# A change to a kernel

A Trainium2 kernel in raw Bass. Each change is traced through the code before it is run; then its result is given, and at the end why.

## The inputs

From the reference program:

~~~python
D_MODEL = 1024
BATCH = 1
SEQ = 512
DEPTH = 1
DEC_BATCH = 8
DEC_SEQ = 4
PAST_LEN = 4096
PAGE_SIZE = 128
D_MIX = D_MODEL
D_CONV = D_MIX // 2
CONV_GROUPS = 8
CONV_W = 3
D_MLSTM = D_MIX - D_CONV
MLSTM_HEADS = 4
MLSTM_DH = D_MLSTM // MLSTM_HEADS
MLSTM_CHUNK = 64
D_IN = 3 * D_CONV + 4 * D_MLSTM + 2 * MLSTM_HEADS
PEER_HEADS = 8
PEER_NKEYS = 128
PEER_NEXP = PEER_NKEYS * PEER_NKEYS
PEER_DKEY = 256
PEER_DHALF = PEER_DKEY // 2
PEER_TOPK = 16
PEER_BLOCK = 256
EPS = 1e-6
kernel_name = "hybrid_conv_mlstm_peer_adaln_step"
_drawn_inputs = setup_inputs
def setup_inputs(seed: int = 0) -> dict:
    key = jax.random.key(seed)
    ks = jax.random.split(key, 32)
    nrm = jax.random.normal
    f32 = jnp.float32
    D = D_MODEL
    return {
        "x_prompt": nrm(ks[0], (BATCH, SEQ, D), f32),
        "x_sample": nrm(ks[1], (DEC_BATCH, DEC_SEQ, D), f32),
        "c_prompt": nrm(ks[2], (BATCH, D), f32),
        "c_sample": nrm(ks[3], (DEC_BATCH, D), f32),
        "state_conv": 0.5 * nrm(ks[4], (DEPTH, DEC_BATCH, CONV_W - 1, D_CONV), f32),
        "state_mlstm_C": 0.1 * nrm(ks[5], (DEPTH, DEC_BATCH, MLSTM_HEADS, MLSTM_DH, MLSTM_DH), f32),
        "state_mlstm_n": 0.1 * nrm(ks[6], (DEPTH, DEC_BATCH, MLSTM_HEADS, MLSTM_DH), f32),
        "state_mlstm_m": 0.5 * nrm(ks[7], (DEPTH, DEC_BATCH, MLSTM_HEADS), f32),
        "w_mod": 0.5 * D ** -0.5 * nrm(ks[8], (DEPTH, D, 6 * D), f32),
        "b_mod": 0.02 * nrm(ks[9], (DEPTH, 6 * D), f32),
        "g_mix": 1.0 + 0.02 * nrm(ks[10], (DEPTH, D), f32),
        "w_in": D ** -0.5 * nrm(ks[11], (DEPTH, D, D_IN), f32),
        "w_conv": CONV_W ** -0.5 * nrm(ks[12], (DEPTH, CONV_W, D_CONV), f32),
        "b_i": 0.1 * nrm(ks[13], (DEPTH, MLSTM_HEADS), f32),
        "b_f": jnp.linspace(3.0, 6.0, MLSTM_HEADS, dtype=f32)[None, :] + 0.1 * nrm(ks[14], (DEPTH, MLSTM_HEADS), f32),
        "g_conv": 1.0 + 0.02 * nrm(ks[15], (DEPTH, D_CONV), f32),
        "g_mlstm": 1.0 + 0.02 * nrm(ks[16], (DEPTH, D_MLSTM), f32),
        "w_out": D_MIX ** -0.5 * nrm(ks[17], (DEPTH, D_MIX, D), f32),
        "g_ffn": 1.0 + 0.02 * nrm(ks[18], (DEPTH, D), f32),
        "w_pq": D ** -0.5 * nrm(ks[19], (DEPTH, D, PEER_HEADS * PEER_DKEY), f32),
        "sub_keys": PEER_DHALF ** -0.5 * nrm(ks[20], (DEPTH, 2, PEER_HEADS, PEER_NKEYS, PEER_DHALF), f32),
        "u_tab": D ** -0.5 * nrm(ks[21], (DEPTH, PEER_NEXP, D), f32),
        "v_tab": nrm(ks[22], (DEPTH, PEER_NEXP, D), f32),
        "g_final": 1.0 + 0.02 * nrm(ks[23], (D,), f32),
    }
def setup_inputs(seed=0):
    import zlib
    import numpy as np
    out = dict(_drawn_inputs(seed))
    spreads = {}
    factors = {'g_conv': 50.509, 'g_mlstm': 50.652, 'g_final': 25.113, 'g_ffn': 14.475}
    for name, (base, spread) in spreads.items():
        noise = np.random.default_rng([zlib.crc32(name.encode()), seed]).standard_normal(out[name].shape)
        drawn = base * np.exp(spread * noise) if base else spread * noise
        out[name] = __import__('jax').numpy.asarray(drawn.astype(out[name].dtype))
    for name, factor in factors.items():
        out[name] = (out[name] * factor).astype(out[name].dtype)
    return out
~~~

## The kernel

This version passes the check below. Parts that the changes do not touch are left out, as marked.

~~~python
from contextlib import ExitStack
import concourse.bass as bass
from concourse import mybir
F32 = mybir.dt.float32
F32R = mybir.dt.float32r
U32 = mybir.dt.uint32
ALU = mybir.AluOpType
ACT = mybir.ActivationFunctionType
AXX = mybir.AxisListType.X
P = 128
D = 1024
KT = D // P
TP = 512
NB, NL = 8, 4
TS = NB * NL
T = TP + TS
HF = T // 2
NH = 4
DH = 128
DC = 512
CT = DC // P
NSEQ = 1 + NB
# ... lines 23 to 26 left out
NMA, NMS, NMOD = 8, 20, 24
PAIR_AFTER = {n: NMA + i for i, n in enumerate((1, 2, 3, 5, 6, 7, 9, 10, 11, 13, 14, 15))}
NQ, NC, NOUT, NPQ = 16, 12, KT, HP
U_CONV = 1 + NQ
U_OUT = U_CONV + NC
U_PQ = U_OUT + NOUT
NU = U_PQ + NPQ
RAW = 6
TABS = 4
GR = 32 + NH
# ... lines 37 to 41 left out
for _name, _n in (("g_mix", KT), ("g_ffn", KT), ("g_final", KT), ("g_conv", CT), ("g_mlstm", NH),
                  ("w_conv", 3 * CT), ("b_mod", 6 * KT)):
# ... lines 44 to 60 left out
UG = 6
NIT = 2 * P
L2_DOTS = 10
# ... lines 64 to 78 stand in the diff
AT_UNIT = {i: p for p, (kind, i, u) in enumerate(STREAM) if kind == "unit"}
N_YT = NCH + 121
S_YX = 122
# ... lines 82 to 96 left out
def build(nc, a, o):
    with ExitStack() as ctx:
        base, top = 17408, 229344
        ctx.enter_context(nc.sbuf_tensor("arena", [P, (top - 16512) // 4 - 8], F32))
        def at(name, shape, offset, dt=F32):
            n = 4
            for s in shape[1:]:
                n *= s
            assert base <= offset and offset + n <= top and offset % 32 == 0, (name, offset, n)
            return nc.alloc_sbuf_tensor_at(name, shape, dt, offset=offset)
        pos = [base]
        def keep(name, shape, dt=F32):
# ... lines 109 to 111 left out
            t = at(name, shape, pos[0], dt)
            pos[0] += -(-n // 32) * 32
            return t
        xT = keep("xT", [P, KT, T])
        mod = keep("mod", [P, 6 * KT, NSEQ])
        amod = keep("amod", [P, 2, KT, NSEQ])
# ... lines 118 to 123 left out
        bmask = keep("bmask", [TS, NB])
        sel = keep("sel", [NH, NH, P])
        eps = keep("eps", [P, 1])
        idle = keep("idle", [P, 2])
# ... lines 128 to 133 stand in the diff
        R0 = pos[0]
        MIX_AT = R0
        RAW_AT = R0 + 23392
# ... lines 137 to 142 left out
        TAIL = C_AT + 17408 + 8224 + 768
# ... lines 144 to 155 left out
        xc = at("xc", [P, CT, T], C_AT)
        bg = at("bg", [P, CT, T], C_AT + 8704)
        up = at("up", [P, CT, 2 + TP], C_AT + 17408)
        us = at("us", [P, CT, NB, 2 + NL], C_AT + 17408 + 8224)
# ... lines 160 to 171 left out
        bselr = at("bselr", [GR, NH, P], TAIL + 6 * 2176 + 256 + 2048, F32R)
        cp = at("cp", [P, CT, 2], WS_AT + 16384)
        cs = at("cs", [P, CT, NB, 2], WS_AT + 16384 + 32)
        grp = at("grp", [GR, T], TAIL + 2176)
        erow = at("erow", [GR, T], TAIL + 2 * 2176)
        drow = at("drow", [GR, T], TAIL + 3 * 2176)
        grHi = at("grHi", [GR, T], C_AT + 17408 + 2 * 2176, F32R)
        grLo = at("grLo", [GR, T], C_AT + 17408 + 3 * 2176, F32R)
# ... lines 180 to 188 left out
        ktok = mix("ktok", [P, NH + 1, DH])
        vtok = mix("vtok", [P, NH + 1, DH])
        vw = mix("vw", [P, NH, DH + 1])
        er = mix("er", [P, EW + TS])
        vsw = mix("vsw", [TS, DH])
        vsm = mix("vsm", [TS, NB, DH])
        csb = mix("csb", [P, NB, DH])
        cst = mix("cst", [P, NH, DH])
        wsm = mix("wsm", [TS, NB])
        npo = mix("npo", [P, NH])
        n0 = mix("n0", [P, NH, NB])
        at_ = TAIL + 6 * 2176 + 256
        wib = at("wib", [P, NH, TS + NB], at_)
# ... lines 202 to 204 left out
        nso = at("nso", [P, NH, NB], at_ + 1824)
        bsel = at("bsel", [8, CT, P], MIX_AT)
        c2 = at("c2", [P, KT, 2 * NSEQ], MIX_AT + 2048, F32R)
# ... lines 208 to 213 stand in the diff
        sc = at("sc", [P, NST, HP, NKEY], Z_AT)
        qT = at("qT", [P, 2, T], Z_AT + 40960)
# ... lines 216 to 264 left out
        ps = ctx.enter_context(nc.psum_tensor("ps", [P, 8, 512], F32))
        def pair(n):
            s = 0 if U_CONV <= n < U_OUT else 2 * (n % 2)
# ... lines 268 to 277 left out
            return (0, 1, 6, 7)[n % 4]
        def sem(name):
# ... lines 280 to 286 stand in the diff
        s_sq = sem("square_ready")
        s_ssq = sem("square_added")
# ... lines 289 to 292 left out
        s_modr = sem("mod_rows_ready")
# ... lines 294 to 305 left out
        s_ev = sem("projection_evacuated")
# ... lines 307 to 326 left out
        s_den = sem("denominator_done")
        s_drow = sem("denominator_rows_ready")
# ... lines 329 to 335 left out
        s_hm = sem("head_output_ready")
        s_vw = sem("weighted_values_ready")
        s_stp = sem("state_product_done")
        s_stc = sem("state_ready")
# ... lines 340 to 343 left out
        s_y = sem("mixer_normed")
# ... lines 345 to 379 left out
        s_dch = sem("vector_chain")
# ... lines 381 to 385 left out
            def link(ins):
                n[0] += 1
                ins.then_inc(s, 1)
                eng.wait_ge(s, n[0])
# ... lines 390 to 396 left out
        def over(ap, n):
            return ap.unsqueeze(len(ap.shape)).broadcast_to(list(ap.shape) + [n])
        block = ctx.enter_context(nc.Block())
# ... lines 400 to 405 stand in the diff
                    if kind == "unit":
                        sp.wait_ge(s_wlo, i + 1)
                    elif NMA <= i < NMS:
                        sp.wait_ge(s_mlo, 2 * (i - NMA) + u + 1)
                    else:
                        sp.wait_ge(s_modp, i + 1)
# ... lines 412 to 419 stand in the diff
            sp.dma_start(n0[:], a["n0"]).then_inc(s_n0, 16)
# ... lines 421 to 427 stand in the diff
                sp.wait_ge(s_stc, h + 1)
                sp.dma_start(o["C_s"][:, h], csb[:]).then_inc(s_out, 16)
                if h + 1 < NH:
                    sp.wait_ge(s_out, 16 * (h + 1))
                    sp.dma_start(csb[:], a["C0"][:, h + 1]).then_inc(s_c0, 16)
            sp.dma_start(o["C_p"], cst[:]).then_inc(s_out, 16)
            sp.dma_start(o["n_p"], npo[:]).then_inc(s_out, 16)
            sp.dma_start(o["n_s"], nso[:]).then_inc(s_out, 16)
            sp.dma_start(o["m"], mout).then_inc(s_out, 16)
            sp.wait_ge(s_convout, 1)
            sp.dma_start(o["conv_p"], cp[:]).then_inc(s_out, 16)
            sp.dma_start(o["conv_s"], cs[:]).then_inc(s_out, 16)
            for q in range(p, AT_UNIT[U_PQ]):
                load(q)
            sp.wait_ge(s_gbc, CT + NH)
            sp.dma_start(keys[:], a["keys"]).then_inc(s_key, 16)
            for q in range(AT_UNIT[U_PQ], len(STREAM)):
                load(q)
            def table(n):
                if n >= TABS:
                    sp.wait_ge(s_tlo, n - TABS + 1)
                sp.dma_start(tab[:, n % TABS], a["tab"][n].rearrange("p (k e) -> p k e", k=KT)).then_inc(s_tab[n % TABS], 16)
            def gelu_back(c):
                if c >= 4:
                    sp.wait_ge(s_gcp, c - 3)
                sp.dma_start(gin[:, c % 4], ga_dram[c]).then_inc(s_gin[c % 4], 16)
            def gates_back(q):
                if q >= 2:
                    sp.wait_ge(s_alo, 4 * (q - 1))
                sp.dma_start(gt[:, q % 2], gt_dram[q].rearrange("p b (c t) -> p b c t", c=4)).then_inc(s_gt[q % 2], 16)
            sp.wait_ge(s_out, 160)
            for n in range(NCH - 4):
                table(n)
            sp.wait_ge(s_gst2, 16 * (NTB + 1))
            for b in range(2):
                sp.wait_ge(s_gas[b], 16 * 8)
# ... lines 464 to 471 left out
            for b in range(2):
                sp.wait_ge(s_gas[b], 16 * 65)
# ... lines 474 to 482 left out
            for k in range(KT):
                sp.wait_ge(s_yo, k + 1)
                sp.dma_start(o["y"][:, k], yo[:, k]).then_inc(s_out, 16)
            sp.wait_ge(s_out, 16 * (10 + KT))
        @block.gpsimd
        def _(pool):
# ... lines 489 to 497 left out
            link(pool.affine_select(out=bsel[:], in_=bsel[:], compare_op=ALU.is_ge, fill=0.0, base=0,
                                    pattern=[[P, CT], [1, P]], channel_multiplier=-64))
            pool.affine_select(out=bsel[:], in_=bsel[:], compare_op=ALU.is_ge, fill=0.0, base=63,
                               pattern=[[-P, CT], [-1, P]], channel_multiplier=64)
            pool.affine_select(out=ident[:], in_=ident[:], compare_op=ALU.not_equal, fill=1.0, base=0,
                               pattern=[[-1, P]], channel_multiplier=1)
            for q in range(2):
                link(pool.affine_select(out=id2[:], in_=id2[:], compare_op=ALU.not_equal, fill=1.0, base=-q * NSEQ,
                                        pattern=[[-1, NSEQ]], channel_multiplier=1))
# ... lines 507 to 510 left out
            link(pool.affine_select(out=bmask[:], in_=bmask[:], compare_op=ALU.is_ge, fill=0.0, base=0,
                                    pattern=[[-NL, NB]], channel_multiplier=1))
            pool.affine_select(out=bmask[:], in_=bmask[:], compare_op=ALU.is_ge, fill=0.0, base=NL - 1,
                               pattern=[[NL, NB]], channel_multiplier=-1)
            link(pool.affine_select(out=smask[:], in_=smask[:], compare_op=ALU.is_ge, fill=0.0, base=0,
                                    pattern=[[-NL, NB], [0, NL]], channel_multiplier=1))
            pool.affine_select(out=smask[:], in_=smask[:], compare_op=ALU.is_ge, fill=0.0, base=0,
                               pattern=[[1, TS]], channel_multiplier=-1).then_inc(s_const, 1)
            for p, (kind, i, u) in enumerate(STREAM):
                if kind == "unit":
# ... lines 521 to 523 left out
                elif NMA <= i < NMS:
                    pool.wait_ge(s_mhi, 2 * (i - NMA) + u + 1)
                    if i > NMA:
# ... lines 527 to 544 left out
        def _(pe):
            mm = nc.tensor.matmul
            def square_sum(r):
                pe.wait_ge(s_ssq, KT * (r + 1))
                for h in range(2):
                    last = mm(ps[:, 4 + h, 0:HF], ones[:], rs[:, h * HF:(h + 1) * HF], start=True, stop=True)
                last.then_inc(s_nrm, 1)
            def unit(n, free, made=None):
                pe.wait_ge(s_wlo, n + 1)
                if free:
                    pe.wait_ge(s_ev, free)
                for k in range(KT):
# ... lines 557 to 559 left out
                    for w, x, first, end in ((lo, hHi, k == 0, False), (hi, hHi, False, False),
                                             (hi, hLo, False, k == KT - 1)):
                        for h in range(2):
                            last = mm(pair(n)[:, h], w, x[:, k, h * HF:(h + 1) * HF], start=first, stop=end)
                last.then_inc(s_pj, 1)
# ... lines 565 to 577 stand in the diff
                for k in range(KT):
                    last = mm(ps[0:NSEQ, mod_bank(m), 0:2 * P], cT[:, k, :], raw[:, p:p + 2, k, :], start=(k == 0), stop=(k == KT - 1))
                last.then_inc(s_modp, 1)
            def mod_rows_split(m):
                pe.wait_ge(s_mlo, 2 * (m - NMA + 1))
                pe.wait_ge(s_modr, m - 1)
                for k in range(KT):
                    for w in (mLo, mHi[:, m % 2]):
                        last = mm(ps[0:2 * NSEQ, mod_bank(m), 0:2 * P], c2[:, k, :], w[:, :, k, :],
                                  start=(k == 0 and w is mLo), stop=(k == KT - 1 and w is not mLo))
                last.then_inc(s_modp, 1)
            def mod_columns(m):
                bank, c = (6 if m < NMA // 2 else 2, 18 * (m % 4)) if m < NMA else (7, 18 * (m - (NMA if m < NMS else NMS)))
                pe.wait_ge(s_modr, m + 1)
                for u in range(2):
                    if NMA <= m < NMS:
# ... lines 594 to 600 stand in the diff
            pe.wait_ge(s_silu, 1)
            for m in range(NMA):
# ... lines 603 to 609 stand in the diff
            pe.wait_ge(s_c2, 1)
            for n in range(1, U_CONV):
                unit(n, max(n - 1, 0))
                m = PAIR_AFTER.get(n - 1)
                if m is not None:
                    mod_columns(m)
                m = PAIR_AFTER.get(n)
                if m is not None:
                    mod_rows_split(m)
                if n == 13:
                    pe.wait_ge(s_rows, 1)
                    pe.wait_ge(s_rowx, 1)
                    for h in range(NH):
                        mm(ps[:, 6, 40 * h:40 * h + TS + NB], sel[:, h, :], small[:, 10:50], start=True, stop=True)
                    for w, src in enumerate((row_r, row_li)):
                        for i in range(NH + 1):
                            m = P if i < NH else TS
                            c = 160 + (w * (NH + 1) + i) * NH
                            last = nc.tensor.transpose(ps[0:m, 6, c:c + NH], src[0:NH, i * P:i * P + m], ident[0:NH, 0:NH])
                    last.then_inc(s_col, 1)
# ... lines 630 to 635 stand in the diff
                    for q in range(2):
                        last = mm(ps[0:GR, q, 0:HF], fsel[:, src, :], sq[:, slot, q * HF:(q + 1) * HF],
                                  start=(slot == 0), stop=(slot == 1))
                last.then_inc(s_gst, 1)
            for h in range(NH):
                if h == 0:
                    pe.wait_ge(s_ev, U_CONV)
                    pe.wait_ge(s_colc, 1)
                else:
                    pe.wait_ge(s_stc, h)
# ... lines 646 to 650 left out
                mm(ps[:, 6, :], sel[:, h, :], row_m[:, 0:TP], start=True, stop=True)
                mm(ps[:, 5, 320:320 + TS], sel[:, h, :], row_m[:, TP:T], start=True, stop=True).then_inc(s_bc, 1)
                conv_unit(AFTER_T[h])
                pe.wait_ge(s_tokc, h + 1)
                pe.wait_ge(s_er, h + 1)
                for i, (b, c) in enumerate(((3, 0), (4, 0), (5, 0), (4, 384))):
                    mm(ps[:, b, c:c + TP - i * P], zk[:, h, i * P:(i + 1) * P], zq[:, h, i * P:TP], start=True, stop=True)
                mm(ps[0:TS, 5, 256:256 + TS], zk[:, h, TP:T], zq[:, h, TP:T], start=True, stop=True).then_inc(s_sp, 1)
                if h:
                    pe.wait_ge(s_ev, AFTER_T[h] + 1)
# ... lines 661 to 666 stand in the diff
                       start=(i == 0), stop=(i == NH - 1))
                pe.wait_ge(s_c0, 16 * (h + 1))
                pe.wait_ge(s_qn, 1)
                for b in range(NB):
                    mm(ps[:, 2, 256 + b * NL:256 + (b + 1) * NL], csb[:, b, :], qwi[:, h, b * NL:(b + 1) * NL],
                       start=(b == 0), stop=False)
                mm(ps[:, 2, 256:256 + TS], vtok[0:TS, NH, :], er[0:TS, EW:EW + TS], start=False, stop=True).then_inc(s_num, 1)
                if h == 0:
                    pe.wait_ge(s_mods, 1)
                for i in range(NH):
                    mm(ps[0:GR, 7, i * P:TP], dsel[:, h, :], er[:, EOFF[i]:EOFF[i] + TP - i * P],
                       start=(h == 0 and i == 0), stop=(h == NH - 1 and i == NH - 1))
# ... lines 679 to 697 stand in the diff
                rows = slice(0, 8) if i < CT else slice(32, GR)
                for x in (grHi, grLo):
                    for h in range(2):
                        last = mm(bcast_pair(i)[:, h], bselr[rows, i % 4, :], x[rows, h * HF:(h + 1) * HF],
                                  start=(x is grHi), stop=(x is grLo))
# ... lines 703 to 716 stand in the diff
                unit(n, n - 1, 2 * KT if j == 0 else None)
            def key_scores(j):
                pe.wait_ge(s_ev, U_PQ + j + 1)
# ... lines 720 to 724 left out
                for i, t0 in enumerate(STILES):
                    last = mm(ps[:, b + i // 4, i % 4 * P:(i % 4 + 1) * P], qT[:, j % 2, t0:t0 + P], keys[:, j, :],
# ... lines 727 to 736 left out
            for k in range(KT):
                for x in (hHi, hLo):
                    last = mm(h_rows[:, k * P:(k + 1) * P], x[:, k, TD:T], identR[:], start=(x is hHi), stop=(x is hLo))
            last.then_inc(s_hr, 1)
            def product(n, hi_in, lo_in, bank):
                pe.wait_ge(s_tlo, n + 1)
                for k in range(KT):
                    hi, lo = tHi[:, n % SPL, k, :], tLo[:, n % SPL, k, :]
                    for w, x, first, end in ((lo, hi_in, k == 0, False), (hi, hi_in, False, False),
                                             (hi, lo_in, False, k == KT - 1)):
                        last = mm(ps[:, bank, 0:TD], w, x[:, k, 0:TD], start=first, stop=end)
                last.then_inc(s_prod, 1)
            def gate_product(st):
# ... lines 750 to 752 left out
                for t in range(STEP_TOK):
                    out = ps[:, 4 + t // 4, t % 4 * P:(t % 4 + 1) * P]
                    last = mm(out, oh2[:, st % 2, t, :], w1[:, st % 2, t, :], start=True, stop=True)
# ... lines 756 to 782 left out
        def _(act):
            link = linker(act, s_ach)
            f = nc.scalar.activation
            def square(r, k):
                if r:
                    act.wait_ge(s_x1, KT * (r - 1) + k + 1)
                if k >= 2 or r:
                    act.wait_ge(s_ssq, KT * r + k - 1)
                f(sq[:, k % 2], xT[:, k], ACT.Square).then_inc(s_sq, 1)
# ... lines 792 to 794 left out
            def hi_part(n):
                if n >= NU:
                    return
                p = AT_UNIT[n]
                act.wait_ge(s_raw[p % RAW], 16 * (p // RAW + 1))
                if n >= 2:
                    act.wait_ge(s_pj, n - 1)
                nc.scalar.copy(wHi[:, n % 2], raw[:, p % RAW]).then_inc(s_whi, 1)
# ... lines 803 to 805 left out
            def h_hi(r, k):
                act.wait_ge(s_xn, KT * r + k + 1)
                f(hHi[:, k, 0:TP], hf[:, k, 0:TP], ACT.Identity, bias=mod[:, 3 * r * KT + k, 0:1]).then_inc(s_hhi, 1)
            def evacuate(n, out, func=ACT.Identity, scale=1.0):
                act.wait_ge(s_pj, n + 1)
                f(out.rearrange("p (h t) -> p h t", h=2), pair(n), func, scale=scale).then_inc(s_ev, 1)
            act.sem_inc(s_gelu, 2)
            act.wait_ge(s_cond, 16)
# ... lines 814 to 823 stand in the diff
                    return
                if m >= NMA + 2:
                    act.wait_ge(s_modp, m - 1)
                for u in range(2):
# ... lines 828 to 852 stand in the diff
            for n in range(1, U_CONV):
                kind, i = (n - 1) // 4, (n - 1) % 4
# ... lines 855 to 862 stand in the diff
                    f(row_t[:], row_t[:], ACT.Ln, bias=1.0).then_inc(s_rowe, 1)
                if n == 9:
# ... lines 865 to 868 left out
                if n == 14:
                    act.wait_ge(s_col, 1)
                    f(wib[:].rearrange("p h c -> p (h c)"), ps[:, 6, 0:NH * (TS + NB)], ACT.Identity)
                    rows = ps[:, 6, 160:200].rearrange("p (w i h) -> p w i h", w=2, h=NH)
                    f(rcol[:, :, 0:NH, :], rows[:, :, 0:NH, :], ACT.Identity)
                    f(rcol[0:TS, :, NH, :], rows[0:TS, :, NH, :], ACT.Identity).then_inc(s_colc, 1)
            def conv_out(n):
                if n is None:
                    return
                i, kind = (n - U_CONV) // 3, (n - U_CONV) % 3
                if kind == 1:
# ... lines 880 to 882 left out
                    f(us[:, i, :, 2:2 + NL], ps[:, 1, TP - HF:HF].rearrange("p (b l) -> p b l", l=NL),
                      ACT.Identity).then_inc(s_ev, 1)
                else:
                    evacuate(n, (xc if kind == 0 else bg)[:, i])
                hi_part(n + 2)
            def group_squares(i):
# ... lines 889 to 892 left out
                act.wait_ge(s_hm, i + 1)
                f(sq[:, 1], zq[:, i], ACT.Square).then_inc(s_gsq, 1)
            for h in range(NH):
                act.wait_ge(s_tok, h + 1)
                if h:
                    act.wait_ge(s_stp, h)
                f(ktok[:, 0:NH, :], ps[:, 3, :].rearrange("p (i d) -> p i d", i=NH), ACT.Identity)
                f(vtok[:, 0:NH, :], ps[:, 4, :].rearrange("p (i d) -> p i d", i=NH), ACT.Identity)
                f(ktok[0:TS, NH, :], ps[0:TS, 2, 0:P], ACT.Identity)
# ... lines 902 to 906 left out
                f(er[0:TS, EW:EW + TS], er[0:TS, EW:EW + TS], ACT.Exp, scale=-1.0).then_inc(s_ex, 1)
                conv_out(AFTER_T[h])
# ... lines 909 to 914 stand in the diff
            f(drow[32:GR], drow[32:GR], ACT.Square, scale=EPS ** 0.5).then_inc(s_dsq, 1)
            act.wait_ge(s_gsum, 1)
# ... lines 917 to 919 left out
            for k in range(KT):
                act.wait_ge(s_y, k + 1)
                nc.scalar.copy(hHi[:, k], (xc if k < CT else zq)[:, k % 4]).then_inc(s_hhi, 1)
            for n in range(U_OUT, U_PQ):
                k = n - U_OUT
# ... lines 925 to 944 stand in the diff
            def gelu_copy(c):
                act.wait_ge(s_gin[c % 4], 16 * (c // 4 + 1))
# ... lines 947 to 958 left out
            for j in range(HP):
                evacuate(U_PQ + j, qT[:, j % 2])
                hi_part(U_PQ + j + 2)
# ... lines 962 to 1013 left out
            for k in range(KT):
                square(2, k)
            rms(2)
        @block.vector
        def _(v):
            link = linker(v, s_dch)
            tt, tsc, stt = nc.vector.tensor_tensor, nc.vector.tensor_scalar, nc.vector.scalar_tensor_tensor
            def add_square(r, k):
# ... lines 1022 to 1024 left out
                else:
                    v.wait_ge(s_ssq, KT * r + k)
                    tt(rs[:], rs[:], sq[:, k % 2], ALU.add).then_inc(s_ssq, 1)
            def sample_mod(r, func, m):
                hs = smp(hf[:, :, TP:T])
                return tt(hs, hs, over(m, NL), func)
            def norm_tile(r, k):
                stt(hf[:, k, 0:TP], xT[:, k, 0:TP], amod[:, r, k, 0:1], rs[:, 0:TP], ALU.mult, ALU.mult).then_inc(s_xn, 1)
            def lo_tile(r, k):
                v.wait_ge(s_hhi, (2 * KT if r else 0) + k + 1)
                stt(hLo[:, k, 0:TP], hf[:, k, 0:TP], mod[:, 3 * r * KT + k, 0:1], hHi[:, k, 0:TP].bitcast(F32),
                    ALU.add, ALU.subtract).then_inc(s_hlo, 1)
            def make_h(r):
                v.wait_ge(s_rms, r + 1)
                link(nc.vector.reciprocal(rs[:], rs[:]))
                link(tt(hf[:, :, TP:T], xT[:, :, TP:T], rs[:, TP:T].unsqueeze(1).broadcast_to([P, KT, TS]), ALU.mult))
                if r == 0:
                    v.wait_ge(s_modt, NMA // 2)
                    mod_part(KT, 2 * KT, 6, 0)
                    link(stt(amod[:, 0], mod[:, KT:2 * KT], 1.0, over(span("g_mix"), NSEQ), ALU.add, ALU.mult))
                link(sample_mod(r, ALU.mult, amod[:, r, :, 1:NSEQ]))
                if r == 0:
                    for k in range(KT):
                        norm_tile(r, k)
                    v.wait_ge(s_modt, NMA)
                    mod_part(0, KT, 2, 0)
                sample_mod(r, ALU.add, mod[:, 3 * r * KT:(3 * r + 1) * KT, 1:NSEQ]).then_inc(s_smp, 1)
# ... lines 1052 to 1060 left out
            def mod_part(k0, k1, bank, c):
                link(tt(mod[:, k0:k1], ps[:, bank, c:c + (k1 - k0) * NSEQ].rearrange("p (k s) -> p k s", s=NSEQ),
                        over(vec[:, VEC["b_mod"][0] + k0:VEC["b_mod"][0] + k1], NSEQ), ALU.add))
# ... lines 1064 to 1066 left out
            for i in range(CT):
                for q in range(2):
                    nc.vector.memset(fsel[64 * q:64 * q + 64, i, 2 * i + q:2 * i + q + 1], 1.0 / 64)
            for h in range(NH):
                nc.vector.memset(fsel[:, CT + h, 32 + h:33 + h], 1.0 / DH)
# ... lines 1072 to 1074 left out
            nc.vector.tensor_copy(bselr[32:GR], sel[:])
            link(nc.vector.tensor_copy(bselr[0:8], bsel[:]))
            v.wait_ge(s_silu, 1)
# ... lines 1078 to 1087 stand in the diff
            v.wait_ge(s_ev, 1)
            link(nc.vector.tensor_copy(row_lf[:], row_li[32:32 + NH, :]))
            tsc(row_li[0:NH], row_li[0:NH], gbias[:, 0:1], None, ALU.add)
            link(tsc(row_lf[:], row_lf[:], gbias[:, 1:2], None, ALU.add))
# ... lines 1092 to 1094 left out
            link(nc.vector.tensor_tensor_scan(row_b[:], row_z, row_lf[:], 0.0, ALU.mult, ALU.add))
# ... lines 1096 to 1101 left out
            link(nc.vector.tensor_tensor_scan(row_m[:], row_z, row_t[:], 0.0, ALU.add, ALU.max))
# ... lines 1103 to 1105 left out
            link(tt(row_t[:], row_b[:], row_m[:], ALU.add))
            nc.vector.tensor_copy(mout[:, 0:1], row_t[:, TP - 1:TP])
            nc.vector.tensor_copy(mout[:, 1:NSEQ], row_t[:, TP:T].rearrange("p (b l) -> p b l", l=NL)[:, :, NL - 1])
            tsc(row_li[0:NH, 0:TP], row_r[:, 0:TP], row_m[:, TP - 1:TP], None, ALU.subtract)
            tt(row_li[0:NH, TP:T].rearrange("p (b l) -> p b l", l=NL), rsm, over(ml, NL), ALU.subtract)
            tt(wold, m0, ml, ALU.subtract)
            tt(wi.rearrange("p (b l) -> p b l", l=NL), over(m0, NL), ms, ALU.subtract).then_inc(s_rows, 1)
            gv = grp[:].rearrange("p (h t) -> p h t", h=2)
            v.wait_ge(s_rowx, 1)
            nc.vector.memset(drow[:], 0.0)
            nc.vector.tensor_copy(erow[32:GR], row_t[:])
            link(nc.vector.memset(grp[:], EPS))
            link(nc.vector.memset(grp[32:GR], 0.0))
            v.wait_ge(s_n0, 16)
            v.wait_ge(s_colc, 1)
            link(tt(qwi[:], zq[:, :, TP:T], wib[:, :, 0:TS], ALU.mult))
            tt(smp(qn[:]), smp(qwi[:]), over(n0[:], NL), ALU.mult).then_inc(s_qn, 1)
            v.wait_ge(s_modt, NMS)
            mod_part(2 * KT, 5 * KT, 7, 0)
            nc.vector.memset(up[:, :, 0:2], 0.0)
            link(stt(amod[:, 1], mod[:, 4 * KT:5 * KT], 1.0, over(span("g_ffn"), NSEQ), ALU.add, ALU.mult))
            v.sem_inc(s_mods, 1)
            def conv(i):
                v.wait_ge(s_ev, U_CONV + 3 * (i + 1))
                if i == 0:
                    v.wait_ge(s_state, 16)
                yp, ys = xc[:, i, 0:TP], xc[:, i, TP:T].rearrange("p (b l) -> p b l", l=NL)
                tt(up[:, i, 2:2 + TP], up[:, i, 2:2 + TP], yp, ALU.mult)
                link(tt(us[:, i, :, 2:2 + NL], us[:, i, :, 2:2 + NL], ys, ALU.mult))
                for j in range(3):
                    w = col("w_conv", j * CT + i)
                    if j == 0:
                        tsc(yp, up[:, i, j:j + TP], w, None, ALU.mult)
                        last = tsc(ys, us[:, i, :, j:j + NL], w, None, ALU.mult)
                    else:
                        stt(yp, up[:, i, j:j + TP], w, yp, ALU.mult, ALU.add)
# ... lines 1142 to 1147 stand in the diff
                v.sem_inc(s_gacc, 1)
            for h in range(NH):
                if h:
# ... lines 1151 to 1158 left out
                if h:
                    v.wait_ge(s_stp, h)
                tt(vw[:, :, 0:DH], vtok[:, 0:NH, :], over(rcol[:, 1, 0:NH, h], DH), ALU.mult)
                nc.vector.tensor_copy(vw[:, :, DH], rcol[:, 1, 0:NH, h])
# ... lines 1163 to 1168 stand in the diff
                    last = tt(er[:, c:c + P], er[:, c:c + P], cmask[:], ALU.mult)
                link(tt(er[0:TS, EW:EW + TS], er[0:TS, EW:EW + TS], smask[:], ALU.mult))
                if h:
                    group_add(h - 1)
                v.wait_ge(s_sp, h + 1)
                for i, (b, c) in enumerate(((3, 0), (4, 0), (5, 0), (4, 384))):
                    e = er[:, EOFF[i]:EOFF[i] + TP - i * P]
# ... lines 1176 to 1198 stand in the diff
            link(stt(dsm, dsm, -1.0, dsm, ALU.mult, ALU.max))
            tt(dsm, erow[32:GR, TP:T], dsm, ALU.max)
            stt(dp, ps[32:GR, 7, :], -1.0, dp, ALU.mult, ALU.max).then_inc(s_drow, 1)
            group_add(NH - 1)
            v.wait_ge(s_dsq, 1)
            tt(grp[32:GR], grp[32:GR], drow[32:GR], ALU.add).then_inc(s_gsum, 1)
# ... lines 1205 to 1208 left out
            def mixer_lo(k):
                v.wait_ge(s_hhi, KT + k + 1)
                tt(hLo[:, k], (xc if k < CT else zq)[:, k % 4], hHi[:, k].bitcast(F32), ALU.subtract).then_inc(s_hlo, 1)
            for i in range(CT + NH):
                v.wait_ge(s_gbc, i + 1)
                y = (xc if i < CT else zq)[:, i % 4].rearrange("p (h t) -> p h t", h=2)
                stt(y, y, col("g_conv", i) if i < CT else col("g_mlstm", i - CT), bcast_pair(i),
                    ALU.mult, ALU.mult).then_inc(s_y, 1)
# ... lines 1217 to 1219 left out
            for k in range(KT):
                v.wait_ge(s_ev, U_OUT + k + 1)
                xs = xT[:, k, TP:T].rearrange("p (b l) -> p b l", l=NL)
                ms_ = hf[:, k, TP:T].rearrange("p (b l) -> p b l", l=NL)
# ... lines 1224 to 1229 stand in the diff
            v.wait_ge(s_x1, KT)
            make_h(1)
# ... lines 1232 to 1236 left out
            def row_add(q):
# ... lines 1238 to 1241 left out
                else:
                    v.wait_ge(s_item, q)
                    stt(y_rows, ug[:, slot], act_s[:, k:k + 1], y_rows, ALU.mult, ALU.add).then_inc(s_item, 1)
            def sparse(until):
                while items[0] < until:
# ... lines 1247 to 1257 left out
            v.wait_ge(s_modt, NMOD)
# ... lines 1259 to 1277 left out
            for i in range(NST):
# ... lines 1279 to 1285 left out
                tt(cand[:, :, 0:16], halves[:, :, 0, 0:1].broadcast_to([P, PH, PK]), halves[:, :, 1, :], ALU.add)
                link(tt(cand[:, :, 16:RAGGED].rearrange("p h (a b) -> p h a b", b=8), over(halves[:, :, 0, 1:PK], 8),
                        halves[:, :, 1, 0:8].unsqueeze(2).broadcast_to([P, PH, PK - 1, 8]), ALU.add))
# ... lines 1289 to 1306 left out
                tt(best[:, 0, i, :].rearrange("p (h k) -> p h k", k=PK), tcur[:], over(tcur[:, :, 0], PK),
# ... lines 1308 to 1313 left out
                link(stt(pabf[:, 1], pabf[:, 0], -8.0, pabf[:, 1], ALU.mult, ALU.add))
# ... lines 1315 to 1326 left out
                if i == 0:
                    stt(eidx[:], best[:, 1, 0, :], float(NKEY), best[:, 2, 0, :], ALU.mult, ALU.add).then_inc(s_eidx, 1)
# ... lines 1329 to 1333 left out
            tt(w_, w_, over(ssum[:], PK), ALU.mult).then_inc(s_best, 1)
# ... lines 1335 to 1345 left out
            def one_hots(st):
# ... lines 1347 to 1354 left out
                tt(w1[:, st % 2], oh1[:], over(g_cols[:, at_], P), ALU.mult).then_inc(s_oh, 1)
# ... lines 1356 to 1374 left out
            def flush(s):
# ... lines 1376 to 1379 left out
                stt(xT[:, k, 0:TD], ps[:, late_bank(s), 0:TD], mod[:, 5 * KT + k, 0:1], xT[:, k, 0:TD],
                    ALU.mult, ALU.add).then_inc(s_flush, 1)
# ... lines 1382 to 1412 left out
            for k in range(KT):
                stt(yo[:, k], xT[:, k], col("g_final", k), rs[:], ALU.mult, ALU.mult).then_inc(s_yo, 1)
def kernel(**inputs):
# ... lines 1416 to 1427 left out
    conv = units(w_in[:, 0:3 * DC]).reshape(3, CT, P, KT, P)[[0, 2, 1]].transpose(1, 0, 2, 3, 4).reshape(NC, P, KT, P)
    unit = np.concatenate([units(gates), units(w_in[:, 3 * DC:3584]), conv, units(i["w_out"][0]), units(i["w_pq"][0])])
# ... lines 1430 to 1463 left out
~~~

## The check

Each version is built for the chip and then run in the instruction-level simulator with its race detector on. The run must end, and the outputs must be finite and agree with the reference within bounds. A version can fail by a data race, a semaphore race, a deadlock, NaN or inf, wrong values, a read of memory that it has not written, or a refusal by the build. The simulator fills memory that was never written with NaN and refuses most reads of bytes that still belong to an earlier tile.

## Change 1, to the kernel above

~~~diff
--- before.py
+++ after.py
@@ -64,15 +64,17 @@
 N_SHUF = 56
 G_FIRST, G_SPAN = 57, 60
 N_GELU = NCH + 20
-AFTER_T, AFTER_S, AFTER_D, AFTER_ST = ([17, 21, 24, 27], [18, 22, 25, 28], [19, None, None, None], [20, 23, 26, None])
+AFTER_T, AFTER_S, AFTER_D, AFTER_ST = ([17, 21, 24, 28], [18, 22, 25, None], [19, None, 26, None], [20, 23, 27, None])
 def weight_stream():
     order = [("mod", m, u) for m in range(NMA) for u in range(2)] + [("unit", 0, 0)]
     for n in range(1, U_CONV):
         order.append(("unit", n, 0))
         if n in PAIR_AFTER:
             order += [("mod", PAIR_AFTER[n], 0), ("mod", PAIR_AFTER[n], 1)]
-    order += [("unit", n, 0) for n in range(U_CONV, U_PQ + 1)]
-    order += [("mod", m, u) for m in range(NMS, NMOD) for u in range(2)]
+    order += [("unit", n, 0) for n in range(U_CONV, U_OUT + 1)]
+    order += [("mod", m, u) for m in range(NMS, NMS + 2) for u in range(2)]
+    order += [("unit", n, 0) for n in range(U_OUT + 1, U_PQ + 1)]
+    order += [("mod", m, u) for m in range(NMS + 2, NMOD) for u in range(2)]
     return order + [("unit", n, 0) for n in range(U_PQ + 1, NU)]
 STREAM = weight_stream()
 AT_MOD = {(i, u): p for p, (kind, i, u) in enumerate(STREAM) if kind == "mod"}
@@ -128,6 +130,7 @@
         cT = keep("cT", [P, KT, NSEQ])
         pos_sq = pos[0]
         sq = keep("sq", [P, 2, T])
+        pos_rs = pos[0]
         rs = keep("rs", [P, T])
         fsel = keep("fsel", [P, CT + NH, GR])
         dsel = keep("dsel", [P, NH, GR])
@@ -208,6 +211,7 @@
         ident2 = at("ident2", [2 * NSEQ, NSEQ], MIX_AT + 2048 + 576)
         id2 = at("id2", [2 * NSEQ, NSEQ], Z_AT + 4096)
         mrow = at("mrow", [NSEQ, 2, 2 * P], Z_AT)
+        mrow3 = at("mrow3", [NSEQ, 2, 2 * P], pos_rs)
         mrow2 = at("mrow2", [2 * NSEQ, 2, 2 * P], pos_sq)
         mHi = at("mHi", [P, 2, 2, KT, P], C_AT, F32R)
         mLo = at("mLo", [P, 2, KT, P], C_AT + 16384, F32R)
@@ -280,7 +284,7 @@
             return ctx.enter_context(nc.semaphore(name))
         s_vec = sem("small_inputs_landed")
         s_cond = sem("conditions_landed")
-        s_x = sem("x_landed")
+        s_x = [sem(f"x_landed{i}") for i in range(KT // 2)]
         s_const = sem("constants_ready")
         s_raw = [sem(f"raw_landed{i}") for i in range(RAW)]
         s_silu = sem("silu_ready")
@@ -400,6 +404,8 @@
         @block.sync
         def _(sp):
             sp.dma_start(cT[:], a["cT"]).then_inc(s_cond, 16)
+            for k in range(0, KT, 2):
+                sp.dma_start(xT[:, k:k + 2], a["xT"][:, k:k + 2]).then_inc(s_x[k // 2], 16)
             def load(p):
                 if p >= RAW:
                     kind, i, u = STREAM[p - RAW]
@@ -412,8 +418,7 @@
                 sp.dma_start(raw[:, p % RAW], a["w"][p]).then_inc(s_raw[p % RAW], 16)
             for p in range(AT_UNIT[1]):
                 load(p)
-                if p == 1:
-                    sp.dma_start(xT[:], a["xT"]).then_inc(s_x, 16)
+                if p == 5:
                     sp.dma_start(vec[:], a["vecs"]).then_inc(s_vec, 16)
                     sp.dma_start(small[:, 0:10], a["rows"]).then_inc(s_vec, 16)
             sp.dma_start(us[:, :, :, 0:2], a["sconv"]).then_inc(s_state, 16)
@@ -421,7 +426,7 @@
             sp.dma_start(csb[:], a["C0"][:, 0]).then_inc(s_c0, 16)
             p = AT_UNIT[1]
             for h in range(NH):
-                until = AT_UNIT[[26, 29, 32, 35][h]]
+                until = [AT_UNIT[26], AT_UNIT[29], AT_UNIT[31], AT_UNIT[33]][h]
                 for q in range(p, until):
                     load(q)
                 p = until
@@ -565,13 +570,13 @@
             def mod_bank(m):
                 if m < NMA:
                     return m % 2
-                return 4 + m % 2 if m < NMS else 6
+                return 4 + m % 2 if m < NMS else (0, 1, 6, 6)[m - NMS]
             def mod_rows(m):
                 p = AT_MOD[m, 0] % RAW
                 for u in range(2):
                     q = AT_MOD[m, u]
                     pe.wait_ge(s_raw[q % RAW], 16 * (q // RAW + 1))
-                if m >= NMS:
+                if m == NMOD - 1:
                     pe.wait_ge(s_modr, m)
                 elif m >= 2:
                     pe.wait_ge(s_modr, m - 1)
@@ -594,7 +599,8 @@
                         last = mm(ps[:, bank, c + NSEQ * u:c + NSEQ * (u + 1)], mrow2[:, m % 2, u * P:(u + 1) * P], ident2[:],
                                   start=True, stop=True)
                     else:
-                        last = mm(ps[:, bank, c + NSEQ * u:c + NSEQ * (u + 1)], mrow[:, m % 2, u * P:(u + 1) * P],
+                        rows = mrow3 if m in (NMS, NMS + 1) else mrow
+                        last = mm(ps[:, bank, c + NSEQ * u:c + NSEQ * (u + 1)], rows[:, m % 2, u * P:(u + 1) * P],
                                   ident[0:NSEQ, 0:NSEQ], start=True, stop=True)
                 last.then_inc(s_modt, 1)
             pe.wait_ge(s_const, 2)
@@ -603,7 +609,7 @@
                 mod_rows(m)
                 if m:
                     mod_columns(m - 1)
-                if m == NMA - 3:
+                if m == 2:
                     square_sum(0)
             mod_columns(NMA - 1)
             unit(0, 0, 0)
@@ -630,6 +636,15 @@
             def conv_unit(n):
                 if n is not None:
                     unit(n, n)
+            def state_product(h, small_bank, banks):
+                pe.wait_ge(s_vw, h + 1)
+                pe.wait_ge(s_hm, h + 1)
+                for i in range(NH):
+                    mm(ps[:, small_bank, 0:DH + 1], ktok[:, i, :], vw[:, i, :], start=(i == 0), stop=(i == NH - 1))
+                mm(ps[:, small_bank, 136:136 + NB], ktok[0:TS, NH, :], wsm[:], start=True, stop=True)
+                for i, b in enumerate(banks):
+                    last = mm(ps[:, b, :], ktok[0:TS, NH, :], vsm[:, 4 * i:4 * i + 4, :], start=True, stop=True)
+                last.then_inc(s_stp, 1)
             def group_sum(i):
                 pe.wait_ge(s_gsq, i + 1)
                 for slot, src in ((0, i), (1, CT + i)):
@@ -661,6 +676,9 @@
                     group_sum(h - 1)
                     pe.wait_ge(s_gacc, h)
                 conv_unit(AFTER_S[h])
+                if h == NH - 1:
+                    mod_rows(NMS)
+                    mod_rows(NMS + 1)
                 pe.wait_ge(s_p, h + 1)
                 for i in range(NH):
                     mm(ps[:, 6, i * P:TP], vtok[:, i, :], er[:, EOFF[i]:EOFF[i] + TP - i * P],
@@ -679,19 +697,13 @@
                 mm(ps[0:GR, 5, 288:288 + TS], dsel[:, h, :], qn[:, h, :], start=True, stop=False)
                 mm(ps[0:GR, 5, 288:288 + TS], dsel[0:TS, h, :], er[0:TS, EW:EW + TS], start=False, stop=True).then_inc(s_den, 1)
                 conv_unit(AFTER_D[h])
-                pe.wait_ge(s_vw, h + 1)
-                pe.wait_ge(s_hm, h + 1)
-                for i in range(NH):
-                    mm(ps[:, 2, 0:DH + 1], ktok[:, i, :], vw[:, i, :], start=(i == 0), stop=(i == NH - 1))
-                mm(ps[:, 2, 136:136 + NB], ktok[0:TS, NH, :], wsm[:], start=True, stop=True)
-                for i, b in enumerate((3, 4)):
-                    last = mm(ps[:, b, :], ktok[0:TS, NH, :], vsm[:, 4 * i:4 * i + 4, :], start=True, stop=True)
-                last.then_inc(s_stp, 1)
+                if h == NH - 1:
+                    pe.wait_ge(s_modr, NMS + 2)
+                    group_sum(NH - 1)
+                if h < NH - 1:
+                    state_product(h, 2, (3, 4))
                 conv_unit(AFTER_ST[h])
-            pe.wait_ge(s_ev, U_OUT)
-            group_sum(NH - 1)
             pe.wait_ge(s_glo, 1)
-            pe.wait_ge(s_stc, NH)
             for i in range(CT + NH):
                 if i >= 4:
                     pe.wait_ge(s_y, i - 1)
@@ -703,14 +715,16 @@
                 last.then_inc(s_gbc, 1)
             for n in range(U_OUT, U_PQ):
                 unit(n, max(n - 1, U_OUT), KT if n == U_OUT else None)
-            mod_rows(NMS)
-            mod_rows(NMS + 1)
-            mod_columns(NMS)
+                if n == U_OUT:
+                    pe.wait_ge(s_y, CT + NH)
+                    mod_columns(NMS)
+                    mod_columns(NMS + 1)
+                    state_product(NH - 1, 6, (4, 5))
+            pe.wait_ge(s_stc, NH)
+            mod_rows(NMS + 2)
             square_sum(1)
-            mod_rows(NMS + 2)
-            mod_columns(NMS + 1)
+            mod_columns(NMS + 2)
             mod_rows(NMS + 3)
-            mod_columns(NMS + 2)
             mod_columns(NMS + 3)
             def query(j):
                 n = U_PQ + j
@@ -814,10 +828,10 @@
             f(cT[:], cT[:], ACT.Silu).then_inc(s_silu, 1)
             def mod_rows_out(m):
                 act.wait_ge(s_modp, m + 1)
-                if m >= 2:
+                if m >= 2 and m not in (NMS, NMS + 1):
                     act.wait_ge(s_modt, m - 1)
-                rows, n = (mrow2, 2 * NSEQ) if NMA <= m < NMS else (mrow, NSEQ)
-                b = m % 2 if m < NMA else 4 + m % 2 if m < NMS else 6
+                rows, n = (mrow2, 2 * NSEQ) if NMA <= m < NMS else (mrow3 if m in (NMS, NMS + 1) else mrow, NSEQ)
+                b = m % 2 if m < NMA else 4 + m % 2 if m < NMS else (0, 1, 6, 6)[m - NMS]
                 f(rows[:, m % 2], ps[0:n, b, 0:2 * P], ACT.Identity).then_inc(s_modr, 1)
             def mod_hi(m):
                 if m >= NMS:
@@ -828,25 +842,23 @@
                     p = AT_MOD[m, u]
                     act.wait_ge(s_raw[p % RAW], 16 * (p // RAW + 1))
                     nc.scalar.copy(mHi[:, m % 2, u], raw[:, p % RAW]).then_inc(s_mhi, 1)
+            for k in range(KT):
+                act.wait_ge(s_x[k // 2], 16)
+                square(0, k)
             for m in range(NMA):
                 mod_rows_out(m)
-                if m == 0:
-                    act.wait_ge(s_x, 16)
-                if m < KT // 2:
-                    square(0, 2 * m)
-                    square(0, 2 * m + 1)
-                if m == NMA - 3:
+                if m == 1:
                     act.wait_ge(s_const, 2)
                     rms(0)
                 if m == NMA - 2:
                     hi_part(0)
+                    hi_part(1)
             h_hi_samples(0)
             for k in range(KT):
                 h_hi(0, k)
-                if k == 3:
-                    hi_part(1)
             act.wait_ge(s_hlo, KT)
             mod_hi(NMA)
+            mod_hi(NMA + 1)
             evacuate(0, row_li[:])
             hi_part(2)
             dest = (zq, zk, zv, zo)
@@ -855,8 +867,9 @@
                 evacuate(n, dest[kind][:, i], ACT.Sigmoid if kind == 3 else ACT.Identity, DH ** -0.5 if kind == 1 else 1.0)
                 hi_part(n + 2)
                 if n in PAIR_AFTER:
-                    mod_hi(PAIR_AFTER[n] + 1)
                     mod_rows_out(PAIR_AFTER[n])
+                    if PAIR_AFTER[n] + 2 < NMS:
+                        mod_hi(PAIR_AFTER[n] + 2)
                 if n == 4:
                     act.wait_ge(s_rowa, 1)
                     link(f(row_t[:], row_t[:], ACT.Exp))
@@ -909,6 +922,9 @@
                 conv_out(AFTER_S[h])
                 conv_out(AFTER_D[h])
                 conv_out(AFTER_ST[h])
+                if h == NH - 1:
+                    mod_rows_out(NMS)
+                    mod_rows_out(NMS + 1)
             f(idle[:, 0:1], eps[:], ACT.Sqrt)
             group_squares(NH - 1)
             act.wait_ge(s_drow, 1)
@@ -925,20 +941,15 @@
                 evacuate(n, hf[:, k])
                 if k:
                     square(1, k - 1)
-                if n + 2 <= U_PQ:
-                    hi_part(n + 2)
+                hi_part(n + 2)
             square(1, KT - 1)
-            mod_rows_out(NMS)
-            mod_rows_out(NMS + 1)
             rms(1)
+            mod_rows_out(NMS + 2)
             h_hi_samples(1)
             for k in range(KT):
                 h_hi(1, k)
                 if k == 1:
-                    mod_rows_out(NMS + 2)
-                if k == 5:
                     mod_rows_out(NMS + 3)
-            hi_part(U_PQ + 1)
             def t_hi(n):
                 act.wait_ge(s_tab[n % TABS], 16 * (n // TABS + 1))
                 nc.scalar.copy(tHi[:, n % SPL], tab[:, n % TABS]).then_inc(s_thi, 1)
@@ -1078,10 +1089,11 @@
             nc.vector.tensor_copy(ident2[:], id2[:])
             link(nc.vector.tensor_copy(c2[:, :, 0:NSEQ], cT[:]))
             tt(c2[:, :, NSEQ:], cT[:], c2[:, :, 0:NSEQ].bitcast(F32), ALU.subtract).then_inc(s_c2, 1)
-            v.wait_ge(s_x, 16)
-            v.wait_ge(s_vec, 32)
             for k in range(KT):
                 add_square(0, k)
+            v.wait_ge(s_vec, 32)
+            for i in range(KT // 2):
+                v.wait_ge(s_x[i], 16)
             make_h(0)
             link(nc.vector.memset(row_z, 1.0))
             nc.vector.memset(row_z[:, TP:T].rearrange("p (b l) -> p b l", l=NL)[:, :, 0:1], 0.0)
@@ -1142,6 +1154,15 @@
                         last = stt(ys, us[:, i, :, j:j + NL], w, ys, ALU.mult, ALU.add)
                     link(last)
                 tt(xc[:, i], xc[:, i], bg[:, i], ALU.mult).then_inc(s_conv, 1)
+            def state_update(h, small_bank, banks):
+                tt(nso[:, h], n0[:, h], wib[:, h, TS:TS + NB], ALU.mult)
+                link(tt(csb[:], csb[:], over(wib[:, h, TS:TS + NB], DH), ALU.mult))
+                v.wait_ge(s_stp, h + 1)
+                tt(csb[:, 0:4], csb[:, 0:4], ps[:, banks[0], :].rearrange("p (b d) -> p b d", b=4), ALU.add)
+                nc.vector.tensor_copy(cst[:, h], ps[:, small_bank, 0:DH])
+                nc.vector.tensor_copy(npo[:, h:h + 1], ps[:, small_bank, DH:DH + 1])
+                tt(nso[:, h], nso[:, h], ps[:, small_bank, 136:136 + NB], ALU.add)
+                tt(csb[:, 4:8], csb[:, 4:8], ps[:, banks[1], :].rearrange("p (b d) -> p b d", b=4), ALU.add).then_inc(s_stc, 1)
             def group_add(i):
                 v.wait_ge(s_gst, i + 1)
                 link(tt(gv, gv, ps[0:GR, 0:2, 0:HF], ALU.add))
@@ -1163,6 +1184,8 @@
                 tsc(wsm[:], bmask[:], rcol[0:TS, 1, NH, h:h + 1], None, ALU.mult)
                 link(tsc(vsw[:], vtok[0:TS, NH, :], rcol[0:TS, 1, NH, h:h + 1], None, ALU.mult))
                 tt(vsm[:], vsw[:].unsqueeze(1).broadcast_to([TS, NB, DH]), over(bmask[:], DH), ALU.mult).then_inc(s_vw, 1)
+                if h == NH - 1:
+                    conv(h)
                 v.wait_ge(s_ex, h + 1)
                 for i in range(NH):
                     c = EOFF[i]
@@ -1176,23 +1199,17 @@
                     tt(e, e, ps[:, b, c:c + TP - i * P], ALU.mult)
                 tt(er[0:TS, EW:EW + TS], er[0:TS, EW:EW + TS], ps[0:TS, 5, 256:256 + TS], ALU.mult).then_inc(s_p, 1)
                 if h == NH - 1:
-                    conv(h)
                     nc.vector.tensor_copy(cp[:], up[:, :, TP:TP + 2])
                     nc.vector.tensor_copy(cs[:], us[:, :, :, NL:NL + 2]).then_inc(s_convout, 1)
                 v.wait_ge(s_num, h + 1)
                 tt(zq[:, h, 0:TP], ps[:, 6, :], zo[:, h, 0:TP], ALU.mult)
                 tt(zq[:, h, TP:T], ps[:, 2, 256:256 + TS], zo[:, h, TP:T], ALU.mult).then_inc(s_hm, 1)
                 v.wait_ge(s_den, h + 1)
-                tt(drow[32:GR, TP:T], drow[32:GR, TP:T], ps[32:GR, 5, 288:288 + TS], ALU.add)
-                tt(nso[:, h], n0[:, h], wib[:, h, TS:TS + NB], ALU.mult)
-                link(tt(csb[:], csb[:], over(wib[:, h, TS:TS + NB], DH), ALU.mult))
-                v.wait_ge(s_stp, h + 1)
-                tt(csb[:, 0:4], csb[:, 0:4], ps[:, 3, :].rearrange("p (b d) -> p b d", b=4), ALU.add)
-                nc.vector.tensor_copy(cst[:, h], ps[:, 2, 0:DH])
-                nc.vector.tensor_copy(npo[:, h:h + 1], ps[:, 2, DH:DH + 1])
-                tt(nso[:, h], nso[:, h], ps[:, 2, 136:136 + NB], ALU.add)
-                tt(csb[:, 4:8], csb[:, 4:8], ps[:, 4, :].rearrange("p (b d) -> p b d", b=4), ALU.add).then_inc(s_stc, 1)
+                last = tt(drow[32:GR, TP:T], drow[32:GR, TP:T], ps[32:GR, 5, 288:288 + TS], ALU.add)
+                if h == NH - 1:
+                    link(last)
                 if h < NH - 1:
+                    state_update(h, 2, (3, 4))
                     conv(h)
             dp, dsm = drow[32:GR, 0:TP], drow[32:GR, TP:T]
             tt(dp, erow[32:GR, 0:TP], ps[32:GR, 7, :], ALU.max)
@@ -1224,6 +1241,8 @@
                 stt(xT[:, k, 0:TP], hf[:, k, 0:TP], mod[:, 2 * KT + k, 0:1], xT[:, k, 0:TP], ALU.mult, ALU.add)
                 link(tt(ms_, ms_, over(mod[:, 2 * KT + k, 1:NSEQ], NL), ALU.mult))
                 tt(xs, xs, ms_, ALU.add).then_inc(s_x1, 1)
+                if k == 1:
+                    state_update(NH - 1, 6, (4, 5))
                 if k:
                     add_square(1, k - 1)
             add_square(1, KT - 1)
~~~

### Trace

Step 1. Hunks in order.
- AFTER_* lists and the weight stream: conv units are redistributed over heads; mods 20 and 21 move behind unit 29.
- `mrow3` at `pos_rs`, 2048 bytes on the 2176 bytes of `rs`.
- `s_x` becomes four semaphores; xT is loaded in four pairs; vec/rows load at p == 5; SP `until` is 26, 29, 31, 33.
- PE: `mod_bank` (0, 1, 6, 6), the `s_modr` wait, `rows` choice, `square_sum(0)` at m == 2, `state_product`, two mod_rows at head 3, group_sum(3) and broadcast waits, out-projection tail.
- ACT: squares first, rms(0) at m == 1, hi_part(1) earlier, mod_hi one pair earlier, mod rows 20/21 in head 3, later tail.
- Vector: x waits, `state_update`, conv(3) earlier, `link(last)`, update at k == 1.

Step 2. Unit order. Heads run 17,18,19,20 / 21,22,23 / 24,25,26,27 / 28: twelve units, ascending. conv(i) waits `s_ev` 20, 23, 26, 29. Units 19, 22 and 25 are evacuated in heads 0, 1 and 2, so conv(0..2) at the head ends are fed. conv(3) stands before `s_ex` 4 and needs unit 28. PE issues it right after `s_bc`, and ACT evacuates it after its own `s_ex` increment; neither printed line waits on anything after conv(3). No cycle.

Step 3. Stream positions. Mods 0-7 take 0-15, unit 0 is 16, units 1-16 with 24 mod items end at 56, unit 17 is 57, unit 29 is 69, mod 20 is 70/71, mod 21 is 72/73, unit 30 is 74, unit 37 is 81, mod 22 is 82/83, mod 23 is 84/85, unit 38 is 86. `raw[:, p:p+2]` begins at 70%6=4, 72%6=0, 82%6=4, 84%6=0; no pair crosses slot 5.

Step 4. Can SP stall before a csb load? Head 0 loads to 65 and waits item 59 (unit 19). Head 1 loads to 68 and waits item 62 (unit 22), whose hi part follows evacuation of unit 20. Head 2 loads to 74 and waits item 68, `s_wlo` 29; hi_part(28) follows evacuation of 26, which PE runs before state_product(2). csb for head 3 then follows `s_stc` 3. Head 3 loads 75 (unit 29) and 76 (item 70, `s_modp` 21, made in head 3). Then SP waits `s_stc` 4, which now needs unit 30 (item 74, loaded). ACT's hi_part(32) after evacuating 30 needs item 76, loaded too. hi_part(33) needs 77, after `s_stc` 4; vector k == 1 needs only `s_ev` 31, already given. No cycle.

Step 5. Prologue. ACT square(0,k) for k >= 2 waits `s_ssq` k-1; vector add_square no longer stands behind vec. PE at m == 2 runs mod_rows(2), mod_columns(1) with `s_modr` 2, then square_sum(0); ACT gives `s_modr` 2 before rms(0). Items 4 and 5 need no reuse wait. make_h(0) reads all xT after the four `s_x` waits, and `s_vec` 32 precedes it. hi_part(0) and hi_part(1) need items 16 and 17, which wait items 10 and 11, both mod 5, done by m == 6. Where wHi lies is left out.

Step 6. mod_hi two pairs ahead. It writes `mHi[:, m % 2]` after `s_modp` m-1, so mod m-2 has been used. mod_hi(9) follows `act.wait_ge(s_hlo, KT)` like mod_hi(8); its items 21/22 wait on mod 7 and `s_wlo` 1. At n = 1 mod_hi(10) needs 24/25, waiting `s_mlo` of mod 8, used already since `s_modp` 9 was met. At n = 2 mod_hi(11) needs item 29, waiting item 23, unit 3; hi_part(3) ran at n = 1. At n = 13 mod_hi(19) u1 waits mod 17 u1, done. mods 8 to 19 are each split once: 8, 9, then PAIR+2 below 20.

Step 7. Banks 0/1 in head 3. mod_rows(20) writes bank 0, mod_rows(21) bank 1. Unit 28 is evacuated by `pe.wait_ge(s_ev, AFTER_T[h] + 1)` = 29, and group_sum(2) is read by `pe.wait_ge(s_gacc, h)` = 3. group_sum(3) writes the same banks after `pe.wait_ge(s_modr, NMS + 2)`, when ACT has read both. ACT reaches group_squares(3) after those rows, so `s_gsq` 4 follows. The removed `s_ev` 29 wait was already met.

Step 8. The removed `s_stc` NH wait before the broadcasts: what did it protect? Banks 2, 3, 4 of the last state product, which no longer happens there. Scores in 3-5 and results in 2 and 6 are read by vector before `s_hm`; bank 5's denominator is now `link(last)`; bank 7 is read before group_add(3), and `s_glo` comes after the gsum stage. The line raising `s_glo` is left out. The new link also orders the drow add before the dsm operations, as the link inside the moved update did: the Trainium skill says a same-engine read after write on VectorE needs a semaphore.

Step 9. Late state product. PE waits `s_y` 8, so broadcast banks are read; mod_columns(20,21) write bank 7 columns 0-35, and the product writes 6, 4, 5. Each matmul group there closes before the next opens. Units 29/30 use 2,3 and 0,1. mod_rows(22) in bank 6 and square_sum(1) in 4/5 come after `pe.wait_ge(s_stc, NH)`. Bank 7 is next written by columns 22/23 at offsets 36 and 54. Inputs ktok, vw, vsm, wib, n0 must survive until then: unit 29 evacuates to hf, whose placement is left out. hf coexists with c2 in the mix area, and the `s_hlo` wait ahead of mHi suggests C_AT, 17408 bytes, exactly xc and bg. wib ends 640 bytes in and nso at 1952, below bselr at 2048.

Step 10. Does `mrow3` meet `rs`? ACT writes it in head 3, long after make_h(0). PE reads it in mod_columns(20,21), after `s_modr` 21 and 22. The next rs writer is add_square(1,0) at k == 1, placed after state_update(3) with its `v.wait_ge(s_stp, h + 1)` = 4; that increment is on the last PE matmul after the column matmuls, and matmuls complete in program order. ACT skips the `s_modt` wait for these two, but they use separate fresh halves.

Step 11. Tail. ACT square(1,2) waits `s_ssq` 9 from vector k == 1; that needs state_product(3), which precedes unit 30 on PE. rms(1) waits square_sum(1), after mod_rows(22), whose items 82/83 wait units 32/33. mod_rows(23) waits `s_modr` 23, bank 6 being shared; mod_columns(22) before it waits the same value. ACT raises it right after rms(1). hi_part(38) needs item 86, waiting unit 36's lo part, made. It is called at n = 36, and the query loop begins with 39, so none is doubled or lost.

Step 12. No fault was followed to a failure. The riskiest new access is `mrow3` on top of `rs`, closed by vector's `s_stp` 4 wait ahead of add_square(1,0). The remaining risk is in unseen placements (hf, wHi, broadcast banks) and later output DMAs. The forecast is that the version passes.

Verdict before the run: it passes the check (chance of passing: 82 in 100).

### Result

The version passed the check. It also gave the right result on a Trainium2 chip.

## Why change 1 passed

A near version failed with a data race:

~~~text
RaceCondition: Single-core race (core 0)
READ(drow_93) without proper synchronization with prior op WRITE(drow_93) which is DVE instruction #241, but this READ is only synchronized with DVE instructions through #236.
Prior Instruction I-16800 : DVE TensorTensor wait:S[denominator_done]>=4 out=[dt.float32@drow_93_set+17920:[[544, 4], [1, 32]]] in=[dt.float32@drow_93_set+17920:[[544, 4], [1, 32]], dt.float32@ps_set+133920:[[4096, 4], [1, 32]]] op=AluOpType.add 
[cut]
~~~

From that version to this one:

~~~diff
--- before.py
+++ after.py
@@ -704,7 +704,4 @@
                     state_product(h, 2, (3, 4))
                 conv_unit(AFTER_ST[h])
-            pe.wait_ge(s_drow, 1)
-            mod_columns(NMS)
-            mod_columns(NMS + 1)
             pe.wait_ge(s_glo, 1)
             for i in range(CT + NH):
@@ -721,4 +718,6 @@
                 if n == U_OUT:
                     pe.wait_ge(s_y, CT + NH)
+                    mod_columns(NMS)
+                    mod_columns(NMS + 1)
                     state_product(NH - 1, 6, (4, 5))
             pe.wait_ge(s_stc, NH)
@@ -1207,5 +1206,7 @@
                 tt(zq[:, h, TP:T], ps[:, 2, 256:256 + TS], zo[:, h, TP:T], ALU.mult).then_inc(s_hm, 1)
                 v.wait_ge(s_den, h + 1)
-                tt(drow[32:GR, TP:T], drow[32:GR, TP:T], ps[32:GR, 5, 288:288 + TS], ALU.add)
+                last = tt(drow[32:GR, TP:T], drow[32:GR, TP:T], ps[32:GR, 5, 288:288 + TS], ALU.add)
+                if h == NH - 1:
+                    link(last)
                 if h < NH - 1:
                     state_update(h, 2, (3, 4))
~~~

Moving the last head's state update past the normalisation removed a guard. Before the change, the `drow[32:GR, TP:T]` add was followed, after the one `nso` multiply, by `link(tt(csb[:], csb[:], ...))`, whose Vector-semaphore wait also covered the add. Now `state_update(NH - 1, 6, (4, 5))` runs only in the out-projection loop, yet `dsm` is read just below the heads. The new `link(last)` under `if h == NH - 1` restores that order. For heads 0 to 2, the link inside `state_update` still does it.

The near version lacked that link. Its message names DVE #241, a TensorTensor add with `denominator_done>=4`, writing 4 partitions by 32 columns of `drow`: exactly this add at h = 3. The later read was synchronised only through #236. The reader is cut off; it is likely the Vector `stt(dsm, dsm, -1.0, dsm, ...)`. The Trainium skill supplies the rule: program order on VectorE does not make a same-engine read-after-write safe. The other two differing hunks move the mod 20 and 21 column matmuls and do not touch `drow`.

`mrow3` on `rs` also holds: `v.wait_ge(s_stp, h + 1)` at 4 precedes `add_square(1, 0)`, and the PE column matmuls precede that increment.

The trace in hindsight. Step 8 decided it: it named `link(last)` as replacing the order that the moved update's link had given. Step 10 closed the other new hazard. At least three steps lean on unprinted lines. Step 9 infers where `hf` lies, and it does not follow the writes of bank 7 after columns 22/23: the bank `b` in `key_scores` is left out. Step 5 leaves wHi's place open, and step 8 the line raising `s_glo`. The pass shows that the simulator found no fault from these placements and banks; the separate chip result was right too.

To carry over. When a block containing a `link` is moved away, list the earlier same-engine Vector writes that its wait also covered, and check that each still has a wait before its next reader.
